# Start-up of the attention phase: key, query and value loads, the first block's score maxima, and the high/low split of the values

A Trainium2 kernel in raw Bass, reviewed for correctness before it was run.

## The reference

~~~python
import jax, jax.numpy as jnp
from jax import lax
import numpy as np
D_MODEL = 1024
BATCH = 1
SEQ = 2048
DEPTH = 2
D_MIX = D_MODEL
DN_HEADS = 4
DN_HEAD_K = 128
DN_HEAD_V = 128
DN_QK = DN_HEADS * DN_HEAD_K
DN_V = DN_HEADS * DN_HEAD_V
DN_CONV_DIM = 2 * DN_QK + DN_V
CONV_K = 5
DN_CHUNK = 64
N_DIR = 2
ATT_HEADS = 8
ATT_KV_HEADS = 2
ATT_HEAD_DIM = 64
ATT_Q = ATT_HEADS * ATT_HEAD_DIM
ATT_KV = ATT_KV_HEADS * ATT_HEAD_DIM
Q_BLOCK = 128
ROPE_THETA = 10000.0
GRID_W = 64
EPS = 1e-6
IN_SIZES = (DN_CONV_DIM, DN_V, N_DIR * DN_HEADS, N_DIR * DN_HEADS, ATT_Q, ATT_KV, ATT_KV, ATT_Q)
IN_COLS = sum(IN_SIZES)
kernel_name = "hybrid_deltanet_gqa_axial_encoder"
def _rmsnorm(x, w):
    x32 = x.astype(jnp.float32)
    y = x32 * lax.rsqrt(jnp.mean(x32 * x32, axis=-1, keepdims=True) + EPS)
    return (y * w.astype(jnp.float32)).astype(x.dtype)
def _l2norm(x):
    return x * lax.rsqrt(jnp.sum(x * x, axis=-1, keepdims=True) + EPS)
def _gated_delta_rule(q, k, v, g, beta):
    B, T, H, Dk = q.shape
    Dv = v.shape[-1]
    C = DN_CHUNK
    N = T // C
    def chunk(t):
        return jnp.moveaxis(t.reshape(B, N, C, H, t.shape[-1]), 3, 2)
    qc, kc, vc = chunk(q), chunk(k), chunk(v)
    gc = jnp.cumsum(jnp.moveaxis(g.reshape(B, N, C, H), 3, 2), axis=-1)
    bc = jnp.moveaxis(beta.reshape(B, N, C, H), 3, 2)[..., None]
    incl = jnp.tril(jnp.ones((C, C), dtype=bool))
    strict = jnp.tril(jnp.ones((C, C), dtype=bool), -1)
    decay = jnp.exp(jnp.where(incl, gc[..., :, None] - gc[..., None, :], -jnp.inf))
    k_beta = kc * bc
    lower = jnp.where(strict, jnp.einsum('bnhid,bnhjd->bnhij', k_beta, kc) * decay, 0.0)
    a_mat = lower + jnp.eye(C, dtype=lower.dtype)
    rhs = jnp.concatenate([vc * bc, k_beta * jnp.exp(gc)[..., None]], axis=-1)
    sol = lax.linalg.triangular_solve(a_mat, rhs, left_side=True, lower=True, unit_diagonal=True)
    u, w = sol[..., :Dv], sol[..., Dv:]
    attn = jnp.einsum('bnhid,bnhjd->bnhij', qc, kc) * decay
    def step(state, inp):
        q_i, k_i, u_i, w_i, g_i, a_i = inp
        v_new = u_i - jnp.einsum('bhcd,bhde->bhce', w_i, state)
        o_i = (jnp.einsum('bhcd,bhde->bhce', q_i * jnp.exp(g_i)[..., None], state)
               + jnp.einsum('bhij,bhje->bhie', a_i, v_new))
        g_last = g_i[..., -1:]
        k_dec = k_i * jnp.exp(g_last - g_i)[..., None]
        state = state * jnp.exp(g_last)[..., None] + jnp.einsum('bhcd,bhce->bhde', k_dec, v_new)
        return state, o_i
    xs = tuple(jnp.moveaxis(t, 1, 0) for t in (qc, kc, u, w, gc, attn))
    s0 = jnp.zeros((B, H, Dk, Dv), dtype=q.dtype)
    _, o = lax.scan(step, s0, xs)
    return o.transpose(1, 0, 3, 2, 4).reshape(B, T, H, Dv)
def _bidir_delta(q, k, v, g, beta):
    def flip(t):
        return jnp.flip(t, axis=1)
    fwd = _gated_delta_rule(q, k, v, g[:, :, 0], beta[:, :, 0])
    bwd = flip(_gated_delta_rule(flip(q), flip(k), flip(v), flip(g[:, :, 1]), flip(beta[:, :, 1])))
    return fwd + bwd
def _deltanet_branch(qkv, z, b, a, conv_w, a_log, dt_bias, norm_w):
    Bsz, T, _ = qkv.shape
    pad = CONV_K // 2
    qkv = jax.nn.silu(lax.conv_general_dilated(
        qkv, conv_w[:, None, :], window_strides=(1,), padding=[(pad, pad)],
        dimension_numbers=('NWC', 'WIO', 'NWC'), feature_group_count=DN_CONV_DIM))
    qkv32 = qkv.astype(jnp.float32)
    q = qkv32[..., :DN_QK].reshape(Bsz, T, DN_HEADS, DN_HEAD_K)
    k = qkv32[..., DN_QK:2 * DN_QK].reshape(Bsz, T, DN_HEADS, DN_HEAD_K)
    v = qkv32[..., 2 * DN_QK:].reshape(Bsz, T, DN_HEADS, DN_HEAD_V)
    q = _l2norm(q) * (DN_HEAD_K ** -0.5)
    k = _l2norm(k)
    beta = jax.nn.sigmoid(b.astype(jnp.float32)).reshape(Bsz, T, N_DIR, DN_HEADS)
    g = -jnp.exp(a_log.astype(jnp.float32)) * jax.nn.softplus(
        a.astype(jnp.float32).reshape(Bsz, T, N_DIR, DN_HEADS) + dt_bias.astype(jnp.float32))
    o = _bidir_delta(q, k, v, g, beta)
    o = _rmsnorm(o, norm_w).reshape(Bsz, T, DN_V)
    return (o * jax.nn.silu(z.astype(jnp.float32))).astype(z.dtype)
def _rope(x, pos):
    d = x.shape[-1]
    inv = ROPE_THETA ** (-jnp.arange(0, d, 2, dtype=jnp.float32) / d)
    ang = pos[:, None] * inv[None, :]
    cos = jnp.concatenate([jnp.cos(ang), jnp.cos(ang)], axis=-1)[:, None, :]
    sin = jnp.concatenate([jnp.sin(ang), jnp.sin(ang)], axis=-1)[:, None, :]
    x32 = x.astype(jnp.float32)
    rot = jnp.concatenate([-x32[..., d // 2:], x32[..., :d // 2]], axis=-1)
    return (x32 * cos + rot * sin).astype(x.dtype)
def _axial_rope(x, row, col):
    h = x.shape[-1] // 2
    return jnp.concatenate([_rope(x[..., :h], row), _rope(x[..., h:], col)], axis=-1)
def _block_attention(q, k, v):
    B, T, Hq, Dh = q.shape
    Hkv = k.shape[2]
    G = Hq // Hkv
    NB = T // Q_BLOCK
    qb = jnp.moveaxis(q.reshape(B, NB, Q_BLOCK, Hkv, G, Dh), 1, 0)
    scale = Dh ** -0.5
    def one_block(q_blk):
        s = jnp.einsum('bqkgd,bskd->bkgqs', q_blk, k).astype(jnp.float32) * scale
        p = jax.nn.softmax(s, axis=-1).astype(v.dtype)
        return jnp.einsum('bkgqs,bskd->bqkgd', p, v)
    o = lax.map(one_block, qb)
    return jnp.moveaxis(o, 0, 1).reshape(B, T, Hq * Dh)
def _attention_branch(q, k, v, z, q_norm_w, k_norm_w, row, col):
    Bsz, T, _ = q.shape
    q = q.reshape(Bsz, T, ATT_HEADS, ATT_HEAD_DIM)
    k = k.reshape(Bsz, T, ATT_KV_HEADS, ATT_HEAD_DIM)
    v = v.reshape(Bsz, T, ATT_KV_HEADS, ATT_HEAD_DIM)
    q = _axial_rope(_rmsnorm(q, q_norm_w), row, col)
    k = _axial_rope(_rmsnorm(k, k_norm_w), row, col)
    o = _block_attention(q, k, v)
    return (o.astype(jnp.float32) * jax.nn.silu(z.astype(jnp.float32))).astype(z.dtype)
def setup_inputs(seed: int = 0) -> dict:
    key = jax.random.key(seed)
    ks = jax.random.split(key, 12)
    f32 = jnp.float32
    x = jax.random.normal(ks[0], (BATCH, SEQ, D_MODEL), f32)
    norm_w = 1.0 + 0.02 * jax.random.normal(ks[1], (DEPTH, D_MODEL), f32)
    w_in = jax.random.normal(ks[2], (DEPTH, D_MODEL, IN_COLS), f32) * D_MODEL ** -0.5
    conv_w = jax.random.normal(ks[3], (DEPTH, CONV_K, DN_CONV_DIM), f32) * CONV_K ** -0.5
    a_log = jnp.log(jax.random.uniform(ks[4], (DEPTH, N_DIR, DN_HEADS), f32, 1.0, 16.0))
    dt = jnp.exp(jax.random.uniform(ks[5], (DEPTH, N_DIR, DN_HEADS), f32, np.log(1e-3), np.log(1e-1)))
    dt_bias = dt + jnp.log(-jnp.expm1(-dt))
    dn_norm_w = 1.0 + 0.02 * jax.random.normal(ks[6], (DEPTH, DN_HEAD_V), f32)
    q_norm_w = 1.0 + 0.02 * jax.random.normal(ks[7], (DEPTH, ATT_HEAD_DIM), f32)
    k_norm_w = 1.0 + 0.02 * jax.random.normal(ks[8], (DEPTH, ATT_HEAD_DIM), f32)
    w_out = jax.random.normal(ks[9], (DEPTH, D_MIX, D_MODEL), f32) * D_MIX ** -0.5
    final_norm_w = 1.0 + 0.02 * jax.random.normal(ks[10], (D_MODEL,), f32)
    return {"x": x, "norm_w": norm_w, "w_in": w_in, "conv_w": conv_w, "a_log": a_log,
            "dt_bias": dt_bias, "dn_norm_w": dn_norm_w, "q_norm_w": q_norm_w, "k_norm_w": k_norm_w,
            "w_out": w_out, "final_norm_w": final_norm_w}
def reference(x, norm_w, w_in, conv_w, a_log, dt_bias, dn_norm_w, q_norm_w, k_norm_w, w_out, final_norm_w):
    T = x.shape[1]
    rows = T // GRID_W
    row = jnp.repeat(jnp.arange(rows, dtype=jnp.float32), GRID_W)
    col = jnp.tile(jnp.arange(GRID_W, dtype=jnp.float32), rows)
    splits = np.cumsum(IN_SIZES)[:-1].tolist()
    for l in range(DEPTH):
        h = _rmsnorm(x, norm_w[l])
        proj = jnp.einsum('btd,dc->btc', h, w_in[l])
        dn_qkv, dn_z, dn_b, dn_a, at_q, at_k, at_v, at_z = jnp.split(proj, splits, axis=-1)
        y_dn = _deltanet_branch(dn_qkv, dn_z, dn_b, dn_a, conv_w[l], a_log[l], dt_bias[l], dn_norm_w[l])
        y_at = _attention_branch(at_q, at_k, at_v, at_z, q_norm_w[l], k_norm_w[l], row, col)
        y = jnp.concatenate([y_dn, y_at], axis=-1)
        x = x + jnp.einsum('btc,cd->btd', y, w_out[l])
    return _rmsnorm(x, final_norm_w)
_drawn_inputs = setup_inputs
def setup_inputs(seed=0):
    import zlib
    import numpy as np
    out = dict(_drawn_inputs(seed))
    spreads = {}
    factors = {'norm_w': 3.069,
     'dn_norm_w': 4.839,
     'q_norm_w': 8.0,
     'k_norm_w': 8.0,
     'final_norm_w': 2.918}
    for name, (base, spread) in spreads.items():
        noise = np.random.default_rng([zlib.crc32(name.encode()), seed]).standard_normal(out[name].shape)
        drawn = base * np.exp(spread * noise) if base else spread * noise
        out[name] = __import__('jax').numpy.asarray(drawn.astype(out[name].dtype))
    for name, factor in factors.items():
        out[name] = (out[name] * factor).astype(out[name].dtype)
    return out
~~~

## The kernel before

This version passed the check below.

Parts that the change does not touch are left out, as marked.

~~~python
from contextlib import ExitStack, contextmanager
import numpy as np
import concourse.bass as bass
from concourse import mybir
P = 128
F32 = mybir.dt.float32
F32R = mybir.dt.float32r
ALU = mybir.AluOpType
ACT = mybir.ActivationFunctionType
AX = mybir.AxisListType
SEQ = 2048
D_MODEL = 1024
DEPTH = 2
KT = D_MODEL // P
NC = SEQ // P
QB = 512
NQ = SEQ // QB
HALF = SEQ // 2
CONV_K = 5
PADW = SEQ + CONV_K - 1
EPS = 1e-6
DN_HEADS = 4
N_DIR = 2
ITEMS = N_DIR * DN_HEADS
ATT_HEADS = 8
KV_HEADS = 2
GROUP = ATT_HEADS // KV_HEADS
DH = 64
SCALE = float(DH) ** -0.5
BLK = 32
N_BLK = P // BLK
M_PAST, M_OFF, M_INCL = range(3)
CONV_TILES = 3 * DN_HEADS
T_V, T_Q, T_K = 0, DN_HEADS, 2 * DN_HEADS
T_AQ = CONV_TILES
T_AK = T_AQ + ATT_HEADS // 2
T_AV = T_AK + 1
T_Z = T_AV + 1
N_TILES = T_Z + 8
WCOLS = KT * P + 8
W_BA = 2 * ITEMS
@contextmanager
def semaphores(nc, names):
    with ExitStack() as stack:
        sems = {n: stack.enter_context(nc.semaphore(n)) for n in names.split()}
# ... lines 46 to 49 left out
class Buffers:
    def __init__(self, nc, stack, phase):
        self.nc, self.stack, self.phase = nc, stack, phase
    def sbuf(self, name, shape, dtype=F32):
        return self.stack.enter_context(self.nc.sbuf_tensor(f"{self.phase}_sb_{name}", shape, dtype))
    def banks(self):
        return self.stack.enter_context(self.nc.psum_tensor(f"{self.phase}_banks", [P, 8, QB], F32))
# ... lines 57 to 362 left out
TABLES = 5
T_LOG, T_BETA, T_END, T_CHUNK, T_NEG_EG = range(TABLES)
DN_D = P
N_QK = ATT_HEADS // 2 + 1
# ... lines 367 to 378 left out
def token_inputs(nc, a, c, l):
# ... lines 380 to 383 left out
    with ExitStack() as stack, semaphores(nc, names) as s:
# ... lines 385 to 418 left out
        with nc.Block() as block:
# ... lines 420 to 535 left out
            def _(dve):
# ... lines 537 to 553 left out
                nc.vector.scalar_tensor_tensor(out=g[:], in0=u[:], scalar=-1.0, in1=e[:], op0=ALU.add,
                                               op1=ALU.subtract).then_inc(step, 1)
                nc.vector.reciprocal(inv[:], u[:]).then_inc(step, 1)
                dve.wait_ge(step, 8)
                nc.vector.tensor_tensor(g[:], g[:], inv[:], ALU.mult).then_inc(step, 1)
                dve.wait_ge(step, 9)
                dve.wait_ge(s["act_step"], 4)
                nc.vector.tensor_tensor(ln[:], ln[:], g[:], ALU.subtract).then_inc(s["g_copied"], 1)
                dve.wait_ge(s["g_copied"], 1)
                nc.vector.scalar_tensor_tensor(out=ln[:], in0=ln[:], scalar=1.0, in1=pos[:], op0=ALU.mult,
# ... lines 564 to 592 left out
                nc.vector.tensor_copy(c.tok[:, T_LOG], g[:]).then_inc(s["g_copied"], 1)
                nc.vector.tensor_tensor(pos[:], mag[:], e[:], ALU.subtract).then_inc(s["g_copied"], 1)
                dve.wait_ge(s["turned"], 1)
                nc.vector.tensor_copy(rows[:, 0, :], ps[:, 7, 0:P]).then_inc(s["copied"], 1)
                dve.wait_ge(s["act_step"], 7)
                nc.vector.tensor_scalar(c.tok[:, T_NEG_EG], c.tok[:, T_NEG_EG], -1.0, None, ALU.mult).then_inc(step, 1)
                dve.wait_ge(s["att_root"], 1)
                nc.vector.reciprocal(att_inv[:], att[:].rearrange("p t h c -> p (t h c)")).then_inc(s["att_root"], 1)
                dve.wait_ge(s["turned"], 2)
                nc.vector.tensor_copy(rows[:, 1, :], ps[:, 5, 0:P]).then_inc(s["copied"], 1)
                nc.vector.tensor_copy(rows[0:n_att - P, 2, :], ps[0:n_att - P, 6, 0:P]).then_inc(s["copied"], 1)
                def split(t):
                    dve.wait_ge(s["hi"], t + 1)
                    nc.vector.tensor_tensor(lo[:, t % 2, :], q[:, t, :], hi[:, t % 2, :].bitcast(F32),
                                            ALU.subtract).then_inc(s["lo"], 1)
                dve.wait_ge(s["const_loaded"], 64)
                def products(t):
                    col = 0 if t < N_QK - 1 else 2
# ... lines 611 to 626 left out
SIDES = range(N_DIR)
HEADS = range(DN_HEADS)
CHUNK_ORDER = [n // 2 if n % 2 == 0 else NC - 1 - n // 2 for n in range(NC)]
GROUP_STEPS = [(0, 2), (2, 6), (6, 10), (10, 14), (14, 16)]
GROUP_READY = [4, 12, 16]
LOCAL_GROUPS = 2
HALF_LANES = P // 2
CHUNK_LANES = DN_HEADS * N_BLK
LANE_LOADS = [1 + last - first for first, last in GROUP_STEPS]
KEY, QUERY = slice(DN_HEADS, 2 * DN_HEADS), slice(0, DN_HEADS)
FIRST_VISITS = NC // 2
COLS = BLK - 1
PARTS = 2 * COLS
LOCAL_COLS = {6: (0, 3), 7: (0, 4), 8: (0, 4), 9: (0, 4), 10: (0, 4), 11: (0, 4), 12: (0, 4), 13: (0, 4)}
SCAN_COLS = {0: [(2, 10)], 1: [(2, 12)], 2: [(2, 9), (3, 3)], 3: [(3, 12)], 4: [(3, 12)], 5: [(3, 4), (4, 6)], 6: [(4, 12)],
             7: [(4, 13)]}
PREPARED = {1: 3, 4: 4}
SCALED = {2: 2, 5: 3, 7: 4}
STORED = {3: 2, 6: 3, 8: 4}
LANES_IN = {1: 3, 4: 4}
# ... lines 647 to 675 left out
def delta_net(nc, a, c, l):
# ... lines 677 to 682 left out
    with ExitStack() as stack, semaphores(nc, names) as s:
# ... lines 684 to 708 left out
        with nc.Block() as block:
            @block.sync
            def _(sp):
# ... lines 712 to 724 left out
                def load_lanes(g):
# ... lines 726 to 731 left out
                    sp.dma_start(lanes.raw(g)[0:(last - first) * CHUNK_LANES],
                                 a.w_blk[first:last].rearrange("c h b s t -> (c h b) s t")).then_inc(s[f"lane_loaded{g % 2}"], 16)
                    for m in range(last - first):
                        lo = HALF_LANES + m * CHUNK_LANES
# ... lines 736 to 748 left out
                def store_lanes(g):
# ... lines 750 to 756 left out
                    for side, src in enumerate((lanes.mat(g)[lower], lanes.mat(g)[upper])):
                        sp.dma_start(a.d_blk[1, first:last, side].rearrange("i h b s t -> i (h b) (s t)"), src) \
                            .then_inc(s["dt_stored"], 16)
                    sp.wait_ge(s["turned"], g + 1)
                    for side, src in enumerate((lanes.inv(g)[lower], lanes.raw(g)[upper])):
                        sp.dma_start(a.d_blk[0, first:last, side].rearrange("i h b s t -> i (h b) (s t)"), src) \
                            .then_inc(s["dd_stored"], 16)
                def load_kq(i):
                    for side in SIDES:
# ... lines 766 to 768 left out
                        sp.dma_start(kq[:, i % 2, side], a.proj[T_Q:T_K + DN_HEADS, :, at:at + P].rearrange("f p t -> p f t")) \
                            .then_inc(s[f"kq_loaded{i % 2}"], 16)
                def load_blocks(tile, kind, i, loaded, stored):
                    group = sum(i >= last for _, last in GROUP_STEPS)
                    sp.wait_ge(stored, 32 * (group + 1))
# ... lines 774 to 858 left out
            def _(pe):
# ... lines 860 to 871 left out
                def local(n):
# ... lines 873 to 875 left out
                    if n >= 2:
                        pe.wait_ge(s["w"], n - 1)
                    each(bank(first), k, k).then_inc(s["gram"], 1)
                    if n >= 2:
                        pe.wait_ge(s["att"], n - 1)
                    each(bank(first + 1), k, q).then_inc(s["qk"], 1)
                    if n >= 2:
                        pe.wait_ge(s["vv"], n - 1)
# ... lines 884 to 909 left out
                def carried(side, j):
                    pe.wait_ge(s[f"kk{side}"], j + 1)
                    each(turned(side), kq[:, j % 2, side, QUERY], state[:, side]).then_inc(s[f"carry{side}"], 1)
                def solve(side, j):
                    pe.wait_ge(s[f"r{side}"], j + 1)
# ... lines 915 to 982 left out
            def _(act):
                def token_decays(n):
# ... lines 985 to 987 left out
                    nc.scalar.activation(dts[:, n % 2], bank(6 + n % 2), ACT.Exp).then_inc(s["dts"], 1)
                def values(n):
                    act.wait_ge(s["vt"], n + 1)
                    for h in HEADS:
# ... lines 992 to 994 left out
                def turn_lanes(g):
                    act.wait_ge(s["part"], PARTS * (g + 1))
                    nc.scalar.copy(lanes.raw(g)[HALF_LANES:P], lanes.inv(g)[HALF_LANES:P].rearrange("p s t -> p t s")) \
                        .then_inc(s["turned"], 1)
                def keys(side, i):
                    act.wait_ge(s[f"kt{side}"], i + 1)
                    if i:
# ... lines 1002 to 1055 left out
            @block.gpsimd
            def _(pool):
                def token_logs(n):
                    if n >= 2:
                        pool.wait_ge(s["sums"], n - 1)
                    incl = masks[:, :, M_INCL, :].unsqueeze(2).broadcast_to([P, N_DIR, DN_HEADS, P])
                    g = c.tok[:, T_LOG, CHUNK_ORDER[n], :].rearrange("p (d h) -> p d h", d=N_DIR)
                    nc.gpsimd.tensor_tensor(logs[:, n % 2], incl, g.unsqueeze(3).broadcast_to([P, N_DIR, DN_HEADS, P]), ALU.mult) \
                        .then_inc(s["logs"], 1)
                def identity(g):
                    if g >= 2:
                        pool.wait_ge(s["dt_stored"], 32 * (g - 1))
                        pool.wait_ge(s["dd_stored"], 32 * (g - 1))
                    nc.gpsimd.memset(lanes.inv(g), 0.0).then_inc(s["inv_set"], 1)
                    pool.wait_ge(s["inv_set"], 2 * g + 1)
                    nc.gpsimd.memset(lanes.diagonal(g), 1.0).then_inc(s["inv_set"], 1)
                def eliminate(g, first, count):
                    if first == 0:
                        pool.wait_ge(s["mat_set"], 2 * g + 2)
                        pool.wait_ge(s["inv_set"], 2 * g + 2)
                    for n in range(first, first + count):
                        factors, row, above, tmp = lanes.column(g, n)
                        done = PARTS * g + 2 * n
                        pool.wait_ge(s["part"], done)
                        nc.gpsimd.tensor_tensor(tmp, factors, row, ALU.mult).then_inc(s["part"], 1)
                        pool.wait_ge(s["part"], done + 1)
                        nc.gpsimd.tensor_tensor(above, above, tmp, ALU.subtract).then_inc(s["part"], 1)
                def masked_scores(side, i):
                    if i:
                        pool.wait_ge(s[f"out{side}"], i)
                    nc.gpsimd.tensor_tensor(am[:, side], att[:, chunk_of(side, i)], mask(side, M_INCL), ALU.mult) \
                        .then_inc(s[f"am{side}"], 1)
                def join_visits(side, j):
                    pool.wait_ge(s["part_loaded"], 32 * (j - FIRST_VISITS + 1))
                    pool.wait_ge(s[f"o{side}"], j + 1)
                    nc.gpsimd.tensor_tensor(o[:, side], o[:, side], first_o[:, side], ALU.add).then_inc(s["joined"], 1)
                def squares(side, j):
                    n = N_DIR * (j - FIRST_VISITS) + side
                    pool.wait_ge(s["joined"], n + 1)
                    if j > FIRST_VISITS:
                        pool.wait_ge(s["mean"], n - 1)
                    nc.gpsimd.tensor_tensor(sq[:, side], o[:, side], o[:, side], ALU.mult).then_inc(s["squared"], 1)
                def normalized(side, j):
                    pool.wait_ge(s["inv_mean"], j - FIRST_VISITS + 1)
                    factor = inv_mean[:, side, :].unsqueeze(2).broadcast_to([P, DN_HEADS, P])
                    nc.gpsimd.tensor_tensor(o[:, side], o[:, side], factor, ALU.mult).then_inc(s["normed"], 1)
                nc.gpsimd.memset(lanes.beta[:], 0.0).then_inc(s["lanes_clear"], 1)
                nc.gpsimd.memset(lanes.raws[:], 0.0).then_inc(s["lanes_clear"], 1)
                pool.wait_ge(s["masks_loaded"], 16)
                for n in range(NC):
                    token_logs(n)
                    if n in (3, 4):
                        identity(n - 3)
                    if n == 5:
                        for tile in (dt, dd):
                            nc.gpsimd.memset(tile[:], 0.0).then_inc(s["zeroed"], 1)
                        for side in SIDES:
                            nc.gpsimd.memset(state[:, side], 0.0).then_inc(s[f"state{side}"], 1)
                eliminate(1, 0, COLS)
                pool.wait_ge(s["att"], NC)
                for side in SIDES:
                    masked_scores(side, 0)
# ... lines 1118 to 1138 left out
            def _(dve):
                def products(n):
# ... lines 1141 to 1145 left out
                    nc.vector.tensor_tensor(att[:, CHUNK_ORDER[n]], bank(3 * (n % 2) + 1), dts[:, n % 2], ALU.mult) \
                        .then_inc(s["att"], 1)
                def eliminate(g, first, count):
                    if first == 0:
                        dve.wait_ge(s["mat_set"], 2 * g + 2)
                        dve.wait_ge(s["inv_set"], 2 * g + 2)
                    for n in range(first, first + count):
                        factors, row, above, tmp = lanes.column(g, n)
                        done = PARTS * g + 2 * n
                        if done:
                            dve.wait_ge(s["part"], done)
                        nc.vector.tensor_tensor(tmp, factors, row, ALU.mult).then_inc(s["part"], 1)
                        dve.wait_ge(s["part"], done + 1)
                        nc.vector.tensor_tensor(above, above, tmp, ALU.subtract).then_inc(s["part"], 1)
                def prepare_lanes(g):
                    dve.wait_ge(s[f"lane_loaded{g % 2}"], 16 * lane_loads(g))
# ... lines 1162 to 1166 left out
                def scale_lanes(g):
                    dve.wait_ge(s["part"], PARTS * (g + 1))
                    nc.vector.tensor_tensor(lanes.mat(g)[0:HALF_LANES], lanes.inv(g)[0:HALF_LANES].rearrange("p s t -> p t s"),
                                            lanes.beta_rows(0, HALF_LANES, g), ALU.mult).then_inc(s["scaled"], 1)
# ... lines 1171 to 1184 left out
                def update(side, i, k):
                    dve.wait_ge(s[f"p{side}"], 3 * i + k)
                    if k == 1:
                        dve.wait_ge(s["dd_loaded"], 64 * (i + 1))
                        if i:
                            dve.wait_ge(s[f"solve{side}"], i)
                    nc.vector.tensor_tensor(y[:, side], dd[:, side], inverse(side), ALU.subtract).then_inc(s[f"y{side}"], 1)
                def visit(side, j):
                    dve.wait_ge(s[f"out{side}"], j + 1)
# ... lines 1194 to 1196 left out
                    if j > FIRST_VISITS:
                        dve.wait_ge(s[f"o_turned{side}"], j - FIRST_VISITS)
                    nc.vector.tensor_tensor(o[:, side], outer(side), oa[:, side], ALU.subtract).then_inc(s[f"o{side}"], 1)
                def new_state(side, j):
                    dve.wait_ge(s[f"ds{side}"], j + 1)
                    dve.wait_ge(s[f"se{side}"], j + 1)
                    nc.vector.tensor_tensor(state[:, side], se[:, side], chain(side), ALU.add).then_inc(s[f"state{side}"], 1)
                def mean_squares(side, j):
                    n = N_DIR * (j - FIRST_VISITS) + side
                    dve.wait_ge(s["squared"], n + 1)
                    if j > FIRST_VISITS:
                        dve.wait_ge(s["inv_mean"], j - FIRST_VISITS)
                    nc.vector.tensor_reduce(mean[:, side, :], sq[:, side], AX.X, ALU.add).then_inc(s["summed"], 1)
                    dve.wait_ge(s["summed"], n + 1)
                    nc.vector.scalar_tensor_tensor(out=mean[:, side, :], in0=mean[:, side, :], scalar=1.0 / DN_D,
# ... lines 1212 to 1270 left out
                    for side in SIDES:
                        new_state(side, j)
                    if more:
                        for side in SIDES:
                            update(side, j + 1, 3)
                    if j in PREPARED:
                        prepare_lanes(PREPARED[j])
                    if j in SCALED:
                        scale_lanes(SCALED[j])
                for side in SIDES:
                    mean_squares(side, NC - 1)
                inverse_root(NC - 1)
                for side in SIDES:
                    gate(side, NC - 1)
N_UNITS = NC
MAX_PLAN = [3, 3, 3, 3, 2, 2, 0, 0]
PAIRS = NC // 2
MAX_DONE = 5
LAG = 2
SLOTS = 4
K_ROWS = DH + NQ
def attention(nc, a, c, l):
    names = ("max_part turned negated unit_done unit_read v_loaded const_loaded ones_set v_split "
             "scores_done exp_done hi_done lo_done pv_done o_copied o_stored0 o_stored1 k_loaded0 k_loaded1 "
             "k_first0 k_first1 passed "
             + " ".join(f"q_loaded{u} q2_loaded{u}" for u in range(SLOTS)))
    NB = ATT_HEADS * NQ
    ROUNDS = NB // SLOTS
    with ExitStack() as stack, semaphores(nc, names) as s:
        b = Buffers(nc, stack, "att")
        k1 = b.sbuf("k1", [P, KV_HEADS, SEQ], F32R)
        k2 = b.sbuf("k2", [K_ROWS, KV_HEADS, SEQ], F32R)
        v = b.sbuf("v", [P, KV_HEADS, NC, DH + 1])
        v_hi = b.sbuf("v_hi", [P, KV_HEADS, NC, DH + 1], F32R)
        v_lo = b.sbuf("v_lo", [P, KV_HEADS, NC, DH + 1], F32R)
        quarter = b.sbuf("quarter", [NQ, NQ, P])
        q1 = b.sbuf("q1", [P, SLOTS, QB], F32R)
        q2 = b.sbuf("q2", [K_ROWS, SLOTS, QB], F32R)
        probs = b.sbuf("probs", [P, 2, 2, QB])
        p_hi = b.sbuf("p_hi", [P, SLOTS, 2, QB], F32R)
        p_lo = b.sbuf("p_lo", [P, SLOTS, 2, QB], F32R)
        part = b.sbuf("part", [P, NQ, NQ])
        top = b.sbuf("top", [P, NQ])
        o = b.sbuf("o", [DH + 1, 2, QB])
        ps = b.banks()
        with nc.Block() as block:
            @block.sync
            def _(sp):
                def load_q(j, slot):
                    head = (slot % 2) * GROUP + j // 2
                    at = (j % 2 * 2 + slot // 2) * QB
                    sp.dma_start(q1[:, slot, :].bitcast(F32), a.att_q[head, :, bass.ds(at, QB)]) \
                        .then_inc(s[f"q_loaded{slot}"], 16)
                    sp.dma_start(q2[0:DH, slot, :].bitcast(F32), a.att_q[head, 0:DH, bass.ds(at, QB)]) \
                        .then_inc(s[f"q2_loaded{slot}"], 16)
                def store(j, slot):
                    head = (slot % 2) * GROUP + j // 2
                    at = (j % 2 * 2 + slot // 2) * QB
                    sp.dma_start(a.att_o[head, :, bass.ds(at, QB)], o[:, slot % 2, :]).then_inc(s[f"o_stored{slot % 2}"], 16)
                for kv in range(KV_HEADS):
                    sp.dma_start(k1[0:DH, kv, :].bitcast(F32), a.att_k[kv, 0:DH]).then_inc(s[f"k_first{kv}"], 16)
                    sp.dma_start(k1[DH:P, kv, :].bitcast(F32), a.att_k[kv, 0:DH]).then_inc(s[f"k_first{kv}"], 16)
                    load_q(0, kv)
                    if kv == 0:
                        sp.dma_start(quarter[:], a.quarter).then_inc(s["const_loaded"], 16)
                    sp.dma_start(k2[0:DH, kv, :].bitcast(F32), a.att_k[kv, DH:P]).then_inc(s[f"k_loaded{kv}"], 16)
                for kv in range(KV_HEADS):
                    sp.dma_start(v[:, kv, :, 0:DH], a.att_v[:, :, kv, :]).then_inc(s["v_loaded"], 16)
                for slot in range(2, SLOTS):
                    load_q(0, slot)
                with sp.Fori(0, ROUNDS - 1) as j:
                    for slot in range(SLOTS):
                        wait_in_loop(sp, s, "scores_done", (j * SLOTS + slot + 1) * PAIRS)
                        load_q(j + 1, slot)
                        wait_in_loop(sp, s, "o_copied", j * SLOTS + slot + 1)
                        store(j, slot)
                for slot in range(SLOTS):
                    sp.wait_ge(s["o_copied"], NB - SLOTS + slot + 1)
                    store(ROUNDS - 1, slot)
                for kv in range(2):
                    sp.wait_ge(s[f"o_stored{kv}"], 16 * (NB // 2))
            @block.gpsimd
            def _(pool):
                nc.gpsimd.memset(v[:, :, :, DH:DH + 1], 1.0).then_inc(s["ones_set"], 1)
            @block.tensor
            def _(pe):
                def max_unit(j, slot, u):
                    tile, keys = u // NQ, u % NQ
                    n = j * SLOTS + slot
                    if u == 0:
                        pe.wait_ge(s[f"q_loaded{slot}"], 16 * j + 16)
                    pe.wait_ge(s["unit_read"], n * N_UNITS + u + 1)
                    nc.tensor.matmul(ps[:, 4 + u % 2, :], q1[:, slot, tile * P:(tile + 1) * P],
                                     k1[:, slot % 2, keys * QB:(keys + 1) * QB], start=True, stop=True) \
                        .then_inc(s["unit_done"], 1)
                def turn_max(j, slot):
                    pe.wait_ge(s["max_part"], j * SLOTS + slot + 1)
                    nc.tensor.transpose(ps[0:NQ, 7, 0:P], top[:], c.ident[:]).then_inc(s["turned"], 1)
                def scores(j, slot, pair):
                    pe.wait_ge(s["exp_done"], (j * SLOTS + slot) * PAIRS + pair + 1)
                    if pair == 0:
                        pe.wait_ge(s[f"q2_loaded{slot}"], 16 * j + 16)
                        pe.wait_ge(s["negated"], j * SLOTS + slot + 1)
                    for m in range(2):
                        keys = slice((2 * pair + m) * P, (2 * pair + m + 1) * P)
                        out = ps[:, 2 * (pair % 2) + m, :]
                        nc.tensor.matmul(out, k1[:, slot % 2, keys], q1[:, slot, :], start=True, stop=False)
                        mm = nc.tensor.matmul(out, k2[:, slot % 2, keys], q2[:, slot, :], start=False, stop=True)
                    mm.then_inc(s["scores_done"], 1)
                def values(j, slot, pair):
                    n = j * SLOTS + slot
                    pe.wait_ge(s["lo_done"], n * PAIRS + pair + 1 + 2)
                    if pair == 0:
                        pe.wait_ge(s["o_copied"], n)
                    kv, at = slot % 2, pair % SLOTS
                    for m in range(2):
                        tile = 2 * pair + m
                        for part_v, part_p in ((v_hi, p_hi), (v_hi, p_lo), (v_lo, p_hi)):
                            first = tile == 0 and part_v is v_hi and part_p is p_hi
                            mm = nc.tensor.matmul(ps[0:DH + 1, 6, :], part_v[:, kv, tile, :], part_p[:, at, m, :],
                                                  start=first, stop=(tile == NC - 1 and part_v is v_lo))
                    mm.then_inc(s["pv_done"], 1)
                def one_block(j, slot, before, after):
                    u = 0
                    for pair in range(PAIRS):
                        units = MAX_PLAN[pair] if after else 0
                        scores(j, slot, pair)
                        for _ in range((units + 1) // 2):
                            max_unit(*after, u)
                            u += 1
                        if pair >= LAG:
                            values(j, slot, pair - LAG)
                        elif before:
                            values(*before, PAIRS + pair - LAG)
                        if pair == MAX_DONE + 1 and after:
                            turn_max(*after)
                        for _ in range(units // 2):
                            max_unit(*after, u)
                            u += 1
                pe.sem_inc(s["exp_done"], 2)
                pe.wait_ge(s["k_first0"], 32)
                for u in range(N_UNITS):
                    max_unit(0, 0, u)
                turn_max(0, 0)
                pe.wait_ge(s["ones_set"], 2)
                for kv in range(KV_HEADS):
                    pe.wait_ge(s[f"k_first{kv}"], 32)
                    pe.wait_ge(s[f"k_loaded{kv}"], 16)
                pe.wait_ge(s["v_split"], 2)
                one_block(0, 0, None, (0, 1))
                for slot in range(1, SLOTS):
                    one_block(0, slot, (0, slot - 1), (slot // (SLOTS - 1), (slot + 1) % SLOTS))
                with pe.Fori(1, ROUNDS - 1) as j:
                    one_block(j, 0, (j - 1, SLOTS - 1), (j, 1))
                    for slot in range(1, SLOTS):
                        one_block(j, slot, (j, slot - 1), (j + slot // (SLOTS - 1), (slot + 1) % SLOTS))
                j = ROUNDS - 1
                one_block(j, 0, (j - 1, SLOTS - 1), (j, 1))
                for slot in range(1, SLOTS):
                    one_block(j, slot, (j, slot - 1), (j, slot + 1) if slot < SLOTS - 1 else None)
                for pair in range(PAIRS - LAG, PAIRS):
                    values(j, SLOTS - 1, pair)
            @block.scalar
            def _(act):
                with act.Fori(0, ROUNDS) as j:
                    for g in range(SLOTS * PAIRS):
                        n, pair = j * SLOTS + g // PAIRS, g % PAIRS
                        act.wait_ge(s["scores_done"], n * PAIRS + pair + 1)
                        act.wait_ge(s["lo_done"], n * PAIRS + pair + 1)
                        nc.scalar.activation(probs[:, pair % 2], ps[:, 2 * (pair % 2):2 * (pair % 2) + 2, :], ACT.Exp,
                                             scale=SCALE).then_inc(s["exp_done"], 1)
                        act.wait_ge(s["exp_done"], n * PAIRS + pair + 1 + 2)
                        act.wait_ge(s["pv_done"], n * PAIRS + pair + 1)
                        nc.scalar.activation(p_hi[:, pair % SLOTS], probs[:, pair % 2], ACT.Copy).then_inc(s["hi_done"], 1)
            @block.vector
            def _(dve):
                def read_units(n, units, u):
                    for w in range(u, u + units):
                        dve.wait_ge(s["unit_done"], n * N_UNITS + w + 1)
                        nc.vector.tensor_reduce(part[:, w // NQ, w % NQ:w % NQ + 1], ps[:, 4 + w % 2, :], AX.X, ALU.max) \
                            .then_inc(s["unit_read"], 1)
                def all_maxima(n):
                    dve.wait_ge(s["unit_read"], n * N_UNITS + N_UNITS + 2)
                    dve.wait_ge(s["turned"], n)
                    nc.vector.tensor_reduce(top[:], part[:], AX.X, ALU.max).then_inc(s["max_part"], 1)
                def minus_max(slot, n):
                    dve.wait_ge(s["turned"], n + 1)
                    turned = ps[0:NQ, 7, 0:P].unsqueeze(1).broadcast_to([NQ, NQ, P])
                    nc.vector.tensor_tensor(q2[DH:K_ROWS, slot, :].rearrange("r (t q) -> r t q", q=P), turned, quarter[:],
                                            ALU.mult).then_inc(s["negated"], 1)
                def low_part(n, pair):
                    dve.wait_ge(s["hi_done"], n * PAIRS + pair + 1)
                    dve.wait_ge(s["pv_done"], n * PAIRS + pair + 1)
                    nc.vector.tensor_tensor(p_lo[:, pair % SLOTS], probs[:, pair % 2], p_hi[:, pair % SLOTS].bitcast(F32),
                                            ALU.subtract).then_inc(s["lo_done"], 1)
                def output(n, kv, before):
                    dve.wait_ge(s["pv_done"], n * PAIRS + PAIRS + SLOTS)
                    dve.wait_ge(s[f"o_stored{kv}"], before)
                    nc.vector.tensor_copy(o[:, kv, :], ps[0:DH + 1, 6, :]).then_inc(s["o_copied"], 1)
                def one_block(n, slot, stored, after):
                    u = 0
                    for pair in range(PAIRS):
                        units = MAX_PLAN[pair] if after else 0
                        read_units(n + 1, (units + 1) // 2, u)
                        if pair > 0:
                            low_part(n, pair - 1)
                        elif stored is not None:
                            low_part(n - 1, PAIRS - 1)
                        read_units(n + 1, units // 2, u + (units + 1) // 2)
                        u += units
                        if pair == LAG - 1 and stored is not None:
                            output(n - 1, (slot + 1) % 2, stored)
                        if pair == MAX_DONE and after:
                            all_maxima(n + 1)
                        if pair == MAX_DONE + 1 and after:
                            minus_max((slot + 1) % SLOTS, n + 1)
                dve.sem_inc(s["unit_read"], 2)
                dve.sem_inc(s["lo_done"], 2)
                dve.sem_inc(s["pv_done"], SLOTS)
                nc.vector.memset(k2[DH:K_ROWS, :, :].bitcast(F32), 1.0).then_inc(s["ones_set"], 1)
                dve.wait_ge(s["const_loaded"], 16)
                read_units(0, N_UNITS, 0)
                all_maxima(0)
                minus_max(0, 0)
                dve.wait_ge(s["v_loaded"], 32)
                dve.wait_ge(s["ones_set"], 2)
                nc.vector.tensor_copy(v_hi[:], v[:]).then_inc(s["v_split"], 1)
                dve.wait_ge(s["v_split"], 1)
                nc.vector.tensor_tensor(v_lo[:], v[:], v_hi[:].bitcast(F32), ALU.subtract).then_inc(s["v_split"], 1)
                one_block(0, 0, None, True)
                for slot in range(1, SLOTS):
                    one_block(slot, slot, 16 * ((slot - 1) // 2), True)
                with dve.Fori(1, ROUNDS - 1) as j:
                    for slot in range(SLOTS):
                        one_block(j * SLOTS + slot, slot, j * (16 * SLOTS // 2) + 16 * ((slot - 1) // 2), True)
                for slot in range(SLOTS):
                    n = NB - SLOTS + slot
                    one_block(n, slot, 16 * ((n - 1) // 2), slot < SLOTS - 1)
                low_part(NB - 1, PAIRS - 1)
                output(NB - 1, 1, 16 * (NB // 2 - 1))
def output_projection(nc, a, c, l):
    names = ("w_loaded0 w_loaded1 scaled gated y_hi y_lo w_hi w_lo proj_done psum_free squared summed "
             "xr_loaded0 xr_loaded1 x_stored0 x_stored1 passed "
             "den_loaded den_done den_stored "
             + " ".join(f"tile_loaded{k}" for k in range(KT)))
    with ExitStack() as stack, semaphores(nc, names) as s:
        b = Buffers(nc, stack, "out")
        y_hi = b.sbuf("y_hi", [P, KT, SEQ], F32R)
        y_lo = b.sbuf("y_lo", [P, KT, SEQ], F32R)
        w_raw = b.sbuf("w_raw", [P, 2, KT * P])
# ... lines 1521 to 1527 left out
        with nc.Block() as block:
# ... lines 1529 to 1610 left out
            @block.gpsimd
            def _(pool):
                pool.sem_inc(s["psum_free"], 4)
            @block.scalar
# ... lines 1615 to 1635 left out
            def _(dve):
                def split_y(k):
                    dve.wait_ge(s["y_hi"], k + 1)
                    nc.vector.tensor_tensor(y_lo[:, k, :], x[:, k % 3, :], y_hi[:, k, :].bitcast(F32),
                                            ALU.subtract).then_inc(s["y_lo"], 1)
                def split_w(u):
                    nc.vector.tensor_tensor(w_lo[:, u].rearrange("p k m -> p (k m)"), w_raw[:, u, :],
                                            w_hi[:, u].rearrange("p k m -> p (k m)").bitcast(F32),
                                            ALU.subtract).then_inc(s["w_lo"], 1)
                split_y(0)
                for u in range(2):
# ... lines 1647 to 1678 left out
def finish(nc, a, c):
    with ExitStack() as stack, semaphores(nc, "const_loaded x_loaded0 x_loaded1 normed stored0 stored1 passed") as s:
        b = Buffers(nc, stack, "fin")
        x = b.sbuf("x", [P, 2, SEQ])
        r = b.sbuf("r", [P, SEQ])
        w = b.sbuf("w", [P, KT])
        with nc.Block() as block:
            @block.sync
            def _(sp):
                sp.dma_start(w[:], a.norm_w[DEPTH]).then_inc(s["const_loaded"], 16)
                sp.dma_start(r[:], a.x_scale.partition_broadcast(P)).then_inc(s["const_loaded"], 16)
                for k in range(KT):
                    if k >= 2:
# ... lines 1692 to 1694 left out
            def _(dve):
                dve.wait_ge(s["const_loaded"], 32)
                for k in range(KT):
                    dve.wait_ge(s[f"x_loaded{k % 2}"], 16 * (k // 2 + 1))
# ... lines 1699 to 1741 left out
def build(nc, a):
    c = Arrays()
    dram = lambda n, shape, dt=F32: nc.dram_tensor(n, shape, dt, kind="Internal").ap()
# ... lines 1745 to 1749 left out
    with ExitStack() as stack:
        sb = lambda n, shape: stack.enter_context(nc.sbuf_tensor(n, shape, F32))
# ... lines 1752 to 1770 left out
        with ExitStack() as inner:
            c.sq_acc = inner.enter_context(nc.sbuf_tensor("sq_acc_in", [P, SEQ], F32))
            load_input(nc, a, c)
            token_scales(nc, a, c, "input")
        with nc.Fori(0, DEPTH) as l:
# ... lines 1776 to 1779 left out
            with ExitStack() as inner:
                c.sq_acc = inner.enter_context(nc.sbuf_tensor("sq_acc", [P, SEQ], F32))
# ... lines 1782 to 1784 left out
_SHAPES = ["x_in", "w_in", "w_ba", "norm_w", "decay", "dn_norm_w", "qk_norm_w", "w_out",
# ... lines 1786 to 1815 left out
def kernel(**inputs):
# ... lines 1817 to 1822 left out
    for name in _SHAPES:
        arrays[f"in_{name}"] = g[name]
        a_dict[name] = nc.dram_tensor(f"in_{name}", g[name].shape, mybir.dt.from_np(g[name].dtype),
                                      kind="ExternalInput").ap()
    a.out = nc.dram_tensor("out_T", (KT, P, SEQ), F32, kind="ExternalOutput").ap()
# ... lines 1828 to 1832 left out
~~~

## The change

The change shortens the time before the attention phase reaches its steady loop. The first 512 keys get their own small loads and semaphore, so the first block's maxima can start early, and those 16 units rotate over six PSUM banks instead of two. The value tile arrives in one contiguous load; ScalarE writes its high part and GpSimd its low part, which takes the split off VectorE. The ones and zeros columns are set directly in `v_hi` and `v_lo`, and TensorE waits for all of this only before its first value product.

~~~diff
--- before.py
+++ after.py
@@ -1288,20 +1288,21 @@
 MAX_DONE = 5
 LAG = 2
 SLOTS = 4
 K_ROWS = DH + NQ
+FIRST_BANKS = 6
 def attention(nc, a, c, l):
-    names = ("max_part turned negated unit_done unit_read v_loaded const_loaded ones_set v_split "
+    names = ("max_part turned negated unit_done unit_read v_loaded const_loaded ones_set k2_ones v_high v_split "
              "scores_done exp_done hi_done lo_done pv_done o_copied o_stored0 o_stored1 k_loaded0 k_loaded1 "
-             "k_first0 k_first1 passed "
+             "k_start k_first0 k_first1 passed "
              + " ".join(f"q_loaded{u} q2_loaded{u}" for u in range(SLOTS)))
     NB = ATT_HEADS * NQ
     ROUNDS = NB // SLOTS
     with ExitStack() as stack, semaphores(nc, names) as s:
         b = Buffers(nc, stack, "att")
         k1 = b.sbuf("k1", [P, KV_HEADS, SEQ], F32R)
         k2 = b.sbuf("k2", [K_ROWS, KV_HEADS, SEQ], F32R)
-        v = b.sbuf("v", [P, KV_HEADS, NC, DH + 1])
+        v = b.sbuf("v", [P, NC, KV_HEADS, DH])
         v_hi = b.sbuf("v_hi", [P, KV_HEADS, NC, DH + 1], F32R)
         v_lo = b.sbuf("v_lo", [P, KV_HEADS, NC, DH + 1], F32R)
         quarter = b.sbuf("quarter", [NQ, NQ, P])
         q1 = b.sbuf("q1", [P, SLOTS, QB], F32R)
@@ -1326,17 +1327,20 @@
                 def store(j, slot):
                     head = (slot % 2) * GROUP + j // 2
                     at = (j % 2 * 2 + slot // 2) * QB
                     sp.dma_start(a.att_o[head, :, bass.ds(at, QB)], o[:, slot % 2, :]).then_inc(s[f"o_stored{slot % 2}"], 16)
-                for kv in range(KV_HEADS):
-                    sp.dma_start(k1[0:DH, kv, :].bitcast(F32), a.att_k[kv, 0:DH]).then_inc(s[f"k_first{kv}"], 16)
-                    sp.dma_start(k1[DH:P, kv, :].bitcast(F32), a.att_k[kv, 0:DH]).then_inc(s[f"k_first{kv}"], 16)
-                    load_q(0, kv)
-                    if kv == 0:
-                        sp.dma_start(quarter[:], a.quarter).then_inc(s["const_loaded"], 16)
-                    sp.dma_start(k2[0:DH, kv, :].bitcast(F32), a.att_k[kv, DH:P]).then_inc(s[f"k_loaded{kv}"], 16)
-                for kv in range(KV_HEADS):
-                    sp.dma_start(v[:, kv, :, 0:DH], a.att_v[:, :, kv, :]).then_inc(s["v_loaded"], 16)
+                sp.dma_start(k1[0:DH, 0, 0:QB].bitcast(F32), a.att_k[0, 0:DH, 0:QB]).then_inc(s["k_start"], 16)
+                sp.dma_start(k1[DH:P, 0, 0:QB].bitcast(F32), a.att_k[0, 0:DH, 0:QB]).then_inc(s["k_start"], 16)
+                load_q(0, 0)
+                sp.dma_start(k1[0:DH, 0, QB:SEQ].bitcast(F32), a.att_k[0, 0:DH, QB:SEQ]).then_inc(s["k_first0"], 16)
+                sp.dma_start(k1[DH:P, 0, QB:SEQ].bitcast(F32), a.att_k[0, 0:DH, QB:SEQ]).then_inc(s["k_first0"], 16)
+                sp.dma_start(quarter[:], a.quarter).then_inc(s["const_loaded"], 16)
+                sp.dma_start(k2[0:DH, 0, :].bitcast(F32), a.att_k[0, DH:P]).then_inc(s["k_loaded0"], 16)
+                sp.dma_start(k1[0:DH, 1, :].bitcast(F32), a.att_k[1, 0:DH]).then_inc(s["k_first1"], 16)
+                sp.dma_start(k1[DH:P, 1, :].bitcast(F32), a.att_k[1, 0:DH]).then_inc(s["k_first1"], 16)
+                load_q(0, 1)
+                sp.dma_start(v[:], a.att_v).then_inc(s["v_loaded"], 16)
+                sp.dma_start(k2[0:DH, 1, :].bitcast(F32), a.att_k[1, DH:P]).then_inc(s["k_loaded1"], 16)
                 for slot in range(2, SLOTS):
                     load_q(0, slot)
                 with sp.Fori(0, ROUNDS - 1) as j:
                     for slot in range(SLOTS):
@@ -1350,9 +1354,14 @@
                 for kv in range(2):
                     sp.wait_ge(s[f"o_stored{kv}"], 16 * (NB // 2))
             @block.gpsimd
             def _(pool):
-                nc.gpsimd.memset(v[:, :, :, DH:DH + 1], 1.0).then_inc(s["ones_set"], 1)
+                nc.gpsimd.memset(v_hi[:, :, :, DH:DH + 1].bitcast(F32), 1.0).then_inc(s["ones_set"], 1)
+                nc.gpsimd.memset(v_lo[:, :, :, DH:DH + 1].bitcast(F32), 0.0).then_inc(s["ones_set"], 1)
+                for kv in range(KV_HEADS):
+                    pool.wait_ge(s["v_high"], kv + 1)
+                    nc.gpsimd.tensor_tensor(v_lo[:, kv, :, 0:DH], v[:, :, kv, :], v_hi[:, kv, :, 0:DH].bitcast(F32),
+                                            ALU.subtract).then_inc(s["v_split"], 1)
             @block.tensor
             def _(pe):
                 def max_unit(j, slot, u):
                     tile, keys = u // NQ, u % NQ
@@ -1361,8 +1370,15 @@
                         pe.wait_ge(s[f"q_loaded{slot}"], 16 * j + 16)
                     pe.wait_ge(s["unit_read"], n * N_UNITS + u + 1)
                     nc.tensor.matmul(ps[:, 4 + u % 2, :], q1[:, slot, tile * P:(tile + 1) * P],
                                      k1[:, slot % 2, keys * QB:(keys + 1) * QB], start=True, stop=True) \
+                        .then_inc(s["unit_done"], 1)
+                def first_unit(u):
+                    keys, tile = u // NQ, u % NQ
+                    if u >= FIRST_BANKS:
+                        pe.wait_ge(s["unit_read"], 2 + u - FIRST_BANKS + 1)
+                    nc.tensor.matmul(ps[:, u % FIRST_BANKS, :], q1[:, 0, tile * P:(tile + 1) * P],
+                                     k1[:, 0, keys * QB:(keys + 1) * QB], start=True, stop=True) \
                         .then_inc(s["unit_done"], 1)
                 def turn_max(j, slot):
                     pe.wait_ge(s["max_part"], j * SLOTS + slot + 1)
                     nc.tensor.transpose(ps[0:NQ, 7, 0:P], top[:], c.ident[:]).then_inc(s["turned"], 1)
@@ -1376,20 +1392,23 @@
                         out = ps[:, 2 * (pair % 2) + m, :]
                         nc.tensor.matmul(out, k1[:, slot % 2, keys], q1[:, slot, :], start=True, stop=False)
                         mm = nc.tensor.matmul(out, k2[:, slot % 2, keys], q2[:, slot, :], start=False, stop=True)
                     mm.then_inc(s["scores_done"], 1)
-                def values(j, slot, pair):
+                def values(j, slot, pair, first=False):
                     n = j * SLOTS + slot
                     pe.wait_ge(s["lo_done"], n * PAIRS + pair + 1 + 2)
                     if pair == 0:
                         pe.wait_ge(s["o_copied"], n)
+                        if first:
+                            pe.wait_ge(s["v_split"], KV_HEADS)
+                            pe.wait_ge(s["ones_set"], 2)
                     kv, at = slot % 2, pair % SLOTS
                     for m in range(2):
                         tile = 2 * pair + m
                         for part_v, part_p in ((v_hi, p_hi), (v_hi, p_lo), (v_lo, p_hi)):
-                            first = tile == 0 and part_v is v_hi and part_p is p_hi
+                            opens = tile == 0 and part_v is v_hi and part_p is p_hi
                             mm = nc.tensor.matmul(ps[0:DH + 1, 6, :], part_v[:, kv, tile, :], part_p[:, at, m, :],
-                                                  start=first, stop=(tile == NC - 1 and part_v is v_lo))
+                                                  start=opens, stop=(tile == NC - 1 and part_v is v_lo))
                     mm.then_inc(s["pv_done"], 1)
                 def one_block(j, slot, before, after):
                     u = 0
                     for pair in range(PAIRS):
@@ -1398,27 +1417,29 @@
                         for _ in range((units + 1) // 2):
                             max_unit(*after, u)
                             u += 1
                         if pair >= LAG:
-                            values(j, slot, pair - LAG)
+                            values(j, slot, pair - LAG, not before)
                         elif before:
                             values(*before, PAIRS + pair - LAG)
                         if pair == MAX_DONE + 1 and after:
                             turn_max(*after)
                         for _ in range(units // 2):
                             max_unit(*after, u)
                             u += 1
                 pe.sem_inc(s["exp_done"], 2)
-                pe.wait_ge(s["k_first0"], 32)
+                pe.wait_ge(s["k_start"], 32)
+                pe.wait_ge(s["q_loaded0"], 16)
                 for u in range(N_UNITS):
-                    max_unit(0, 0, u)
+                    if u == NQ:
+                        pe.wait_ge(s["k_first0"], 32)
+                    first_unit(u)
                 turn_max(0, 0)
-                pe.wait_ge(s["ones_set"], 2)
-                for kv in range(KV_HEADS):
-                    pe.wait_ge(s[f"k_first{kv}"], 32)
-                    pe.wait_ge(s[f"k_loaded{kv}"], 16)
-                pe.wait_ge(s["v_split"], 2)
+                pe.wait_ge(s["k2_ones"], 1)
+                pe.wait_ge(s["k_loaded0"], 16)
+                pe.wait_ge(s["k_first1"], 32)
                 one_block(0, 0, None, (0, 1))
+                pe.wait_ge(s["k_loaded1"], 16)
                 for slot in range(1, SLOTS):
                     one_block(0, slot, (0, slot - 1), (slot // (SLOTS - 1), (slot + 1) % SLOTS))
                 with pe.Fori(1, ROUNDS - 1) as j:
                     one_block(j, 0, (j - 1, SLOTS - 1), (j, 1))
@@ -1431,8 +1452,11 @@
                 for pair in range(PAIRS - LAG, PAIRS):
                     values(j, SLOTS - 1, pair)
             @block.scalar
             def _(act):
+                act.wait_ge(s["v_loaded"], 16)
+                for kv in range(KV_HEADS):
+                    nc.scalar.activation(v_hi[:, kv, :, 0:DH], v[:, :, kv, :], ACT.Copy).then_inc(s["v_high"], 1)
                 with act.Fori(0, ROUNDS) as j:
                     for g in range(SLOTS * PAIRS):
                         n, pair = j * SLOTS + g // PAIRS, g % PAIRS
                         act.wait_ge(s["scores_done"], n * PAIRS + pair + 1)
@@ -1486,18 +1510,17 @@
                             minus_max((slot + 1) % SLOTS, n + 1)
                 dve.sem_inc(s["unit_read"], 2)
                 dve.sem_inc(s["lo_done"], 2)
                 dve.sem_inc(s["pv_done"], SLOTS)
-                nc.vector.memset(k2[DH:K_ROWS, :, :].bitcast(F32), 1.0).then_inc(s["ones_set"], 1)
+                nc.vector.memset(k2[DH:K_ROWS, :, :].bitcast(F32), 1.0).then_inc(s["k2_ones"], 1)
+                for u in range(N_UNITS):
+                    keys, tile = u // NQ, u % NQ
+                    dve.wait_ge(s["unit_done"], u + 1)
+                    nc.vector.tensor_reduce(part[:, tile, keys:keys + 1], ps[:, u % FIRST_BANKS, :], AX.X, ALU.max) \
+                        .then_inc(s["unit_read"], 1)
+                all_maxima(0)
                 dve.wait_ge(s["const_loaded"], 16)
-                read_units(0, N_UNITS, 0)
-                all_maxima(0)
                 minus_max(0, 0)
-                dve.wait_ge(s["v_loaded"], 32)
-                dve.wait_ge(s["ones_set"], 2)
-                nc.vector.tensor_copy(v_hi[:], v[:]).then_inc(s["v_split"], 1)
-                dve.wait_ge(s["v_split"], 1)
-                nc.vector.tensor_tensor(v_lo[:], v[:], v_hi[:].bitcast(F32), ALU.subtract).then_inc(s["v_split"], 1)
                 one_block(0, 0, None, True)
                 for slot in range(1, SLOTS):
                     one_block(slot, slot, 16 * ((slot - 1) // 2), True)
                 with dve.Fori(1, ROUNDS - 1) as j:
~~~

## The check

The check is the build for the chip, then a run in the instruction-level simulator with its race detector on. The run must end, and the outputs must be finite and agree with the reference within bounds. The ways it can end:

A. it passes
B. a data race: two accesses to the same memory (SBUF, PSUM or DRAM) that nothing orders, a PSUM bank conflict among them
C. a semaphore race: a wait that different increments can meet, or an increment or clear that is not ordered with a wait and can change what the wait sees
D. deadlock or hang: instructions wait on each other for ever, whether the build finds the cycle, the simulator stops, or the run times out
E. NaN or inf turns up in an output or on the way
F. wrong values: finite, but they differ from the reference by more than the check allows
G. a read of memory that was never written or still holds another tile's data, or an access out of bounds
H. the build refuses the kernel: no space, an operand or instruction that the hardware rules do not allow, or a check of the builder such as low-precision accumulation
I. the chip stops the program with an error

## The review, before the run

**PSUM banks at the start.** `first_unit` writes `ps[:, u % FIRST_BANKS, :]`, which is banks 0 to 5. Bank 6 (value products) and bank 7 (turned maxima) stay clear.
- Reuse: `unit_read` is seeded with 2, so after unit u-6 is read it stands at 2+(u-6)+1. That is exactly the wait `2 + u - FIRST_BANKS + 1`. Unit 6 waits for 3, unit 15 for 12.
- Units 12 to 15 leave banks 0 to 3 in use, and `scores(0, 0, ...)` writes those same banks. Its `exp_done` wait is met by the seed and gives no protection.
- The protection is `pe.wait_ge(s["negated"], ...)` with value 1. VectorE signals it in `minus_max(0, 0)`, after `all_maxima(0)` has waited for `unit_read` at 16+2 = 18. All 16 reads are therefore over.
- Banks 4 and 5 were last used by units 10 and 11. `max_unit(0, 1, 0)` waits for 17 and the next unit for 18, both later than those reads.

**Maxima indices.** The new order is `keys, tile = u // NQ, u % NQ` on both engines. VectorE stores to `part[:, tile, keys:keys + 1]`, so the reduction over the last axis is still over keys. `unit_done` and `unit_read` still advance by 16, so later block counts are unchanged.

**Key and query loads.**
- Units 0 to 3 read only `k1[:, 0, 0:QB]`, covered by `k_start` at 32 from two loads. At `u == NQ` the wait for `k_first0` at 32 covers the rest.
- `q_loaded0` is awaited before the first unit.
- Block 0 scores read `k2[:, 0]`, after `k2_ones` and `k_loaded0`. Its maxima for slot 1 read `k1[:, 1]`, after `k_first1` at 32, and `max_unit` waits for `q_loaded1`.
- `k_loaded1` is awaited before slot 1 scores. No wait accepts a partial count of two loads.

**Values.**
- The old slice `a.att_v[:, :, kv, :]` matched `[P, NC, DH]`, and the projection has one 128-column value tile. The DRAM array therefore fits `[P, NC, KV_HEADS, DH]`.
- ScalarE waits for `v_loaded` at 16, its only load, and raises `v_high` twice.
- GpSimd waits for `kv + 1`, so its reads of `v` and `v_hi` are ordered after the load through ScalarE.
- PE waits for `v_split` at 2, which also implies both ScalarE writes, and for `ones_set` at 2, both now from GpSimd.
- These waits sit under `first`, which is `not before`. It is true only in `one_block(0, 0, None, (0, 1))`, at pair 2, before PE first reads `v_hi`. Every other `before` is a non-empty tuple. Renaming the local to `opens` keeps the accumulation start flag correct.
- The memset of column DH and the ScalarE write of 0:DH touch disjoint bytes. The old code had the same unordered pattern between memset and load.
- Columns 0:DH plus DH cover all 65, so nothing unwritten is read.

**Progress.** SP issues the initial loads without waits. ScalarE needs only `v_loaded`; GpSimd needs only ScalarE. Neither depends on PE, so PE's new wait cannot close a cycle. VectorE takes `const_loaded` before `minus_max(0, 0)`, which reads `quarter`.

**Numerics.** The denominator column remains 1 in `v_hi` and 0 in `v_lo`. ScalarE Copy into F32R is already the method for `p_hi`. The low part is still the fp32 difference written to an F32R tile.

**Resources.** `v` shrinks from 2080 to 2048 floats per partition. The phase uses 33 semaphores, under the 256 on the core, of which some are reserved. Each new one reaches its full count and is waited for at that count before the phase ends, so a clear between the two layers should meet no pending increment; the helper that does it is not shown.

**Least trusted place.** The GpSimd `tensor_tensor` writes `v_lo` as F32R, and no visible GpSimd instruction had an F32R output before. A builder rule or a different rounding there would be the surprise. The values would still be close, because this is only the residual term.

Chances: A 86%, B 3%, C 2%, D 1%, E 0.5%, F 2%, G 1%, H 4%, I 0.5%.

Forecast: A.

## The result

The version passed the check. It also gave the right result on a Trainium2 chip.

## Which parts matter

Each of these was run through the same check:

- the change without its part at lines 1330 to 1354 (from `for kv in range(KV_HEADS):`) of the kernel before: was refused by the build ("AssertionError: in_.size() = 131072, out.size() = 16384 in_.shape = (128, 16, 64), out.shape = (128, 2, 64) /   line 1843, in kernel: build(nc, a) /   line 1794, in build: attention(nc, a, c, l)")
- the change without its part at lines 1402 to 1421 (from `values(j, slot, pair - LAG)`) of the kernel before: read memory that it had not written, or went out of bounds ("RuntimeError: Attempt to read data for psum tensor att_banks (id: 5) accessed memory that's potentially conflicting with /   - dn_banks (line 56, ")
- the change without its part at lines 1435 to 1499 (from `with act.Fori(0, ROUNDS) as j:`) of the kernel before: was refused by the build ("AssertionError: tensor_copy free size mismatch: AP[0] has 2080 elements per partition, AP[1] has 2048 elements per partition /   line 1849, in kernel: build(nc, a) /   line 1800, in build: attention(nc, a, c, l)")

## Why

The whole change passed the check and gave the right result on a Trainium2 chip. The runs with a part left out show how tightly the parts depend on each other.

**Banks of the first 16 units.** TensorE writes `ps[:, u % FIRST_BANKS, :]` and VectorE reads the same expression.
- A bank is reused only after `pe.wait_ge(s["unit_read"], 2 + u - FIRST_BANKS + 1)`. With the seed of 2, unit 6 waits for 3, so unit 0 has been read. Unit 15 waits for 12, so unit 9 has been read.
- Leaving the seed out of that wait would let unit 6 wait for 1, which the seed already meets, and overwrite bank 0 under a read (not run).
- With lines 1402 to 1421 left out, TensorE kept `max_unit(0, 0, u)`, which writes banks 4 and 5. VectorE's first reduction, u = 0, then reads bank 0, which nothing in this phase has written yet. The simulator stopped on `att_banks` memory "potentially conflicting with" `dn_banks`. The message as printed names no instruction; tying it to that reduction is read from the code.

**From the first maxima to the scores.** Units 12 to 15 occupy banks 0 to 3, which the first scores overwrite. The seeded `exp_done` does not protect them; the `negated` wait does. `minus_max(0, 0)` follows `all_maxima(0)` in VectorE's order, and that waits for `unit_read` at 18.

**Early keys.** `keys, tile = u // NQ, u % NQ` makes units 0 to 3 use only keys 0 to 511, which `k_start` at 32 covers. The wait for `k_first0` at `u == NQ` covers the rest. In the old order unit 1 would already need the second 512 keys, ahead of that wait (not run).

**Layout of `v`.** All users had to move together.
- With the old loads against the new tile, the build refused a source of `(128, 16, 64)` into `(128, 2, 64)`.
- With the old VectorE split, it refused 2080 elements against 2048, since the ones column is no longer in `v`.

**Value split.** `v_loaded` orders the load before ScalarE, `v_high` at `kv + 1` orders ScalarE before GpSimd, and `v_split` at 2 orders GpSimd before TensorE. `ones_set` at 2 covers the two column memsets. Both TensorE waits come before the first value product. Later blocks follow in TensorE's own order.

**What is not settled.** Each run left out a large part and stopped on a mismatch of shape or bank. None shows what dropping a single wait, such as `k_loaded1` or `v_split`, would do.

## On a chip

This version also gave the right result on a Trainium2 chip, so the GpSimd write into the F32R tile `v_lo` ran there without upsetting the output; how it rounds is not shown. The Trainium skill's PSUM page says that a bank collision makes a run end with an error; the bank waits in the code are what rule one out, and the number of chip runs and their timings are not shown.

## The review in hindsight

The forecast was right. The deciding step was to look past the wait that stands in `scores`: "Its `exp_done` wait is met by the seed and gives no protection." The review then found the order that does hold, `negated` after `all_maxima(0)` at 16+2 = 18. It also worked the six-bank reuse out with numbers and did not take the new offset on trust.

The place it trusted least, the GpSimd `tensor_tensor` with an F32R output, was accepted by the build, and the outputs were right in the simulator and on the chip; the values of `v_lo` itself are not shown.

The review deduced the shape of `att_v` from the old slice. The refused build confirms that step: its source side has shape (128, 16, 64), just what the deduction gives for `a.att_v[:, :, kv, :]`.

No real flaw shows in the review.

## What to carry to other kernels

When a start-up path gets its own bank rotation, check that the producer and the consumer use the same bank expression; here one side alone made a read land in memory of an earlier phase. When a tile's layout changes, follow every load, split and copy that touches it, one by one: here two left in the old layout were refused because their shapes or sizes differed, but one whose shapes happen to agree may build and use the wrong elements. Where a semaphore is seeded, put the seed into the arithmetic of each wait, and look for the wait that really protects a bank when the nearest one is already met.
